# Moving the branch outputs to a third-major layout and overlapping their reload and hi/lo split with the last gate and ya products

A Trainium2 kernel in raw Bass, reviewed for correctness before it was run.

## The reference

~~~python
import jax, jax.numpy as jnp
from jax import lax
import numpy as np
D_MODEL = 1024
BATCH = 1
SEQ = 1024
DEPTH = 1
DEC_BATCH = 8
DEC_SEQ = 16
PAST_LEN = 256
CHUNK = 64
QBLK = 128
H_A = 8
DH_A = 64
FOX_W = H_A * DH_A
H_B = 4
DK_B = 128
DV_B = 256
GLA_K = H_B * DK_B
GLA_V = H_B * DV_B
GLA_RANK = 16
GLA_TAU = 16
D_FF = 2816
CONV_W = 3
PLE_DIM = 256
LN_EPS = 1e-5
ALPHA = (2 * DEPTH) ** 0.25
BETA = (8 * DEPTH) ** -0.25
IN_SIZES = (FOX_W, FOX_W, FOX_W, H_A, GLA_K, GLA_K, GLA_V, GLA_V, GLA_RANK, D_MODEL, D_MODEL)
D_IN = FOX_W * 3 + H_A + GLA_K * 2 + GLA_V * 2 + GLA_RANK + D_MODEL * 2
kernel_name = "fox_gla_convffn_deepnorm_stream_step"
def _split_points():
    pts, acc = [], 0
    for s in IN_SIZES[:-1]:
        acc += s
        pts.append(acc)
    return pts
def layer_norm(x, g, b):
    xf = x.astype(jnp.float32)
    mu = jnp.mean(xf, axis=-1, keepdims=True)
    var = jnp.mean(jnp.square(xf - mu), axis=-1, keepdims=True)
    y = (xf - mu) * lax.rsqrt(var + LN_EPS) * g.astype(jnp.float32) + b.astype(jnp.float32)
    return y.astype(x.dtype)
def fox_attend(q, k, v, cq, ck, q_pos, k_pos):
    s = jnp.einsum('bqhd,bkhd->bhqk', q, k).astype(jnp.float32) * (DH_A ** -0.5)
    s = s + jnp.transpose(cq, (0, 2, 1))[..., :, None] - jnp.transpose(ck, (0, 2, 1))[..., None, :]
    mask = k_pos[None, :] <= q_pos[:, None]
    s = jnp.where(mask, s, -jnp.inf)
    p = jax.nn.softmax(s, axis=-1)
    return jnp.einsum('bhqk,bkhd->bqhd', p.astype(v.dtype), v)
def fox_mixer(q, k, v, logf, past):
    T = q.shape[1]
    if past is None:
        c = jnp.cumsum(logf, axis=1)
        outs = []
        for i in range(T // QBLK):
            lo, hi = i * QBLK, (i + 1) * QBLK
            outs.append(fox_attend(q[:, lo:hi], k[:, :hi], v[:, :hi], c[:, lo:hi], c[:, :hi],
                                   jnp.arange(lo, hi), jnp.arange(hi)))
        return jnp.concatenate(outs, axis=1)
    past_k, past_v, past_logf = past
    P = past_k.shape[1]
    k_all = jnp.concatenate([past_k.astype(k.dtype), k], axis=1)
    v_all = jnp.concatenate([past_v.astype(v.dtype), v], axis=1)
    c = jnp.cumsum(jnp.concatenate([past_logf.astype(jnp.float32), logf], axis=1), axis=1)
    return fox_attend(q, k_all, v_all, c[:, P:], c, P + jnp.arange(T), jnp.arange(P + T))
def gla_block(S, inp):
    q, k, v, la = inp
    L = q.shape[2]
    b = jnp.cumsum(la, axis=2)
    tri = jnp.tril(jnp.ones((L, L), dtype=bool))
    diff = b[:, :, :, None, :] - b[:, :, None, :, :]
    decay = jnp.exp(jnp.where(tri[:, :, None], diff, -jnp.inf))
    a = jnp.einsum('bhtc,bhtsc,bhsc->bhts', q, decay, k)
    o = jnp.einsum('bhts,bhsv->bhtv', a, v) + jnp.einsum('bhtc,bhcv->bhtv', q * jnp.exp(b), S)
    b_last = b[:, :, -1:, :]
    S_new = jnp.exp(b_last[:, :, 0, :])[..., None] * S + jnp.einsum('bhsc,bhsv->bhcv', k * jnp.exp(b_last - b), v)
    return S_new, o
def gla_mixer(q, k, v, la, S0):
    B, T, H, _ = q.shape
    L = min(CHUNK, T)
    n = T // L
    def to_blocks(a):
        return a.astype(jnp.float32).reshape(B, n, L, H, a.shape[-1]).transpose(1, 0, 3, 2, 4)
    S_fin, o = lax.scan(gla_block, S0.astype(jnp.float32), (to_blocks(q), to_blocks(k), to_blocks(v), to_blocks(la)))
    o = o.transpose(1, 0, 3, 2, 4).reshape(B, T, H, v.shape[-1])
    return o, S_fin
def trunk_layer(x, p, fox_past, gla_S0, conv_prev,
                w_in, b_fgate, w_a2, b_a2, g_gla, w_a_out, w_b_out, w_o, ln1_g, ln1_b,
                w_up, conv_w, conv_b, w_down, ln2_g, ln2_b, w_pl, w_plg, ln3_g, ln3_b):
    B, T, _ = x.shape
    proj = x @ w_in
    qa, ka, va, fa, qb, kb, vb, rb, a1, ga, gb = jnp.split(proj, _split_points(), axis=-1)
    qa = qa.reshape(B, T, H_A, DH_A)
    ka = ka.reshape(B, T, H_A, DH_A)
    va = va.reshape(B, T, H_A, DH_A)
    logf = jax.nn.log_sigmoid((fa + b_fgate).astype(jnp.float32))
    oa = fox_mixer(qa, ka, va, logf, fox_past)
    ya = oa.reshape(B, T, FOX_W) @ w_a_out
    la = jax.nn.log_sigmoid((a1 @ w_a2 + b_a2).astype(jnp.float32)) / GLA_TAU
    ob, S_fin = gla_mixer(qb.reshape(B, T, H_B, DK_B) * (DK_B ** -0.5), kb.reshape(B, T, H_B, DK_B),
                          vb.reshape(B, T, H_B, DV_B), la.reshape(B, T, H_B, DK_B), gla_S0)
    ob = ob * lax.rsqrt(jnp.mean(jnp.square(ob), axis=-1, keepdims=True) + LN_EPS) \
        * g_gla.astype(jnp.float32).reshape(H_B, DV_B)
    yb = (ob.astype(x.dtype) * jax.nn.silu(rb.reshape(B, T, H_B, DV_B))).reshape(B, T, GLA_V) @ w_b_out
    merged = jax.nn.sigmoid(ga) * ya + jax.nn.sigmoid(gb) * yb
    x1 = layer_norm(ALPHA * x + merged @ w_o, ln1_g, ln1_b)
    up = x1 @ w_up
    ext = jnp.concatenate([conv_prev.astype(up.dtype), up], axis=1)
    conv = conv_b + sum(conv_w[j] * ext[:, j:j + T] for j in range(CONV_W))
    conv_new = ext[:, T:]
    val, gate = jnp.split(conv, 2, axis=-1)
    ffn = (val * jax.nn.gelu(gate)) @ w_down
    x2 = layer_norm(ALPHA * x1 + ffn, ln2_g, ln2_b)
    e = (p @ w_pl) * jax.nn.sigmoid(x2 @ w_plg)
    y = layer_norm(ALPHA * x2 + e, ln3_g, ln3_b)
    return y, ka, va, logf.astype(x.dtype), S_fin.astype(x.dtype), conv_new
def setup_inputs(seed: int = 0) -> dict:
    key = jax.random.key(seed)
    ks = jax.random.split(key, 32)
    def nrm(k, shape, scale):
        return jax.random.normal(k, shape, jnp.float32) * scale
    D = D_MODEL
    return {
        "x_prompt": nrm(ks[0], (BATCH, SEQ, D), 1.0),
        "x_sample": nrm(ks[1], (DEC_BATCH, DEC_SEQ, D), 1.0),
        "cache_fox_k": nrm(ks[2], (DEPTH, DEC_BATCH, PAST_LEN, H_A, DH_A), 1.0),
        "cache_fox_v": nrm(ks[3], (DEPTH, DEC_BATCH, PAST_LEN, H_A, DH_A), 1.0),
        "cache_fox_logf": jax.nn.log_sigmoid(nrm(ks[4], (DEPTH, DEC_BATCH, PAST_LEN, H_A), 1.0) + 3.0),
        "state_gla": nrm(ks[5], (DEPTH, DEC_BATCH, H_B, DK_B, DV_B), 0.1),
        "cache_ffn_conv": nrm(ks[6], (DEPTH, DEC_BATCH, CONV_W - 1, 2 * D_FF), 1.0),
        "p_prompt": nrm(ks[7], (DEPTH, BATCH, SEQ, PLE_DIM), 1.0),
        "p_sample": nrm(ks[8], (DEPTH, DEC_BATCH, DEC_SEQ, PLE_DIM), 1.0),
        "w_in": nrm(ks[9], (DEPTH, D, D_IN), D ** -0.5),
        "b_fgate": jax.random.uniform(ks[10], (DEPTH, H_A), jnp.float32, 1.0, 4.0),
        "w_a2": nrm(ks[11], (DEPTH, GLA_RANK, GLA_K), GLA_RANK ** -0.5),
        "b_a2": nrm(ks[12], (DEPTH, GLA_K), 0.1),
        "g_gla": 1.0 + nrm(ks[13], (DEPTH, GLA_V), 0.05),
        "w_a_out": nrm(ks[14], (DEPTH, FOX_W, D), FOX_W ** -0.5),
        "w_b_out": nrm(ks[15], (DEPTH, GLA_V, D), GLA_V ** -0.5),
        "w_o": nrm(ks[16], (DEPTH, D, D), D ** -0.5 * BETA),
        "ln1_g": 1.0 + nrm(ks[17], (DEPTH, D), 0.05),
        "ln1_b": nrm(ks[18], (DEPTH, D), 0.02),
        "w_up": nrm(ks[19], (DEPTH, D, 2 * D_FF), D ** -0.5),
        "conv_w": nrm(ks[20], (DEPTH, CONV_W, 2 * D_FF), CONV_W ** -0.5),
        "conv_b": nrm(ks[21], (DEPTH, 2 * D_FF), 0.02),
        "w_down": nrm(ks[22], (DEPTH, D_FF, D), D_FF ** -0.5 * BETA),
        "ln2_g": 1.0 + nrm(ks[23], (DEPTH, D), 0.05),
        "ln2_b": nrm(ks[24], (DEPTH, D), 0.02),
        "w_pl": nrm(ks[25], (DEPTH, PLE_DIM, D), PLE_DIM ** -0.5 * BETA),
        "w_plg": nrm(ks[26], (DEPTH, D, D), D ** -0.5),
        "ln3_g": 1.0 + nrm(ks[27], (DEPTH, D), 0.05),
        "ln3_b": nrm(ks[28], (DEPTH, D), 0.02),
    }
def reference(x_prompt, x_sample, cache_fox_k, cache_fox_v, cache_fox_logf, state_gla, cache_ffn_conv,
              p_prompt, p_sample, w_in, b_fgate, w_a2, b_a2, g_gla, w_a_out, w_b_out, w_o, ln1_g, ln1_b,
              w_up, conv_w, conv_b, w_down, ln2_g, ln2_b, w_pl, w_plg, ln3_g, ln3_b):
    hp, hs = x_prompt, x_sample
    kp_l, vp_l, fp_l, sp_l, cp_l = [], [], [], [], []
    ks_l, vs_l, fs_l, ss_l, cs_l = [], [], [], [], []
    for i in range(DEPTH):
        lp = (w_in[i], b_fgate[i], w_a2[i], b_a2[i], g_gla[i], w_a_out[i], w_b_out[i], w_o[i],
              ln1_g[i], ln1_b[i], w_up[i], conv_w[i], conv_b[i], w_down[i], ln2_g[i], ln2_b[i],
              w_pl[i], w_plg[i], ln3_g[i], ln3_b[i])
        S0_p = jnp.zeros((hp.shape[0], H_B, DK_B, DV_B), jnp.float32)
        conv0_p = jnp.zeros((hp.shape[0], CONV_W - 1, 2 * D_FF), hp.dtype)
        hp, kp, vp, fp, sp, cp = trunk_layer(hp, p_prompt[i], None, S0_p, conv0_p, *lp)
        hs, k_s, v_s, f_s, s_s, c_s = trunk_layer(
            hs, p_sample[i], (cache_fox_k[i], cache_fox_v[i], cache_fox_logf[i]),
            state_gla[i], cache_ffn_conv[i], *lp)
        kp_l.append(kp); vp_l.append(vp); fp_l.append(fp); sp_l.append(sp); cp_l.append(cp)
        ks_l.append(k_s); vs_l.append(v_s); fs_l.append(f_s); ss_l.append(s_s); cs_l.append(c_s)
    return (hp, hs,
            jnp.stack(kp_l), jnp.stack(vp_l), jnp.stack(fp_l), jnp.stack(sp_l), jnp.stack(cp_l),
            jnp.stack(ks_l), jnp.stack(vs_l), jnp.stack(fs_l), jnp.stack(ss_l), jnp.stack(cs_l))
_drawn_inputs = setup_inputs
def setup_inputs(seed=0):
    import zlib
    import numpy as np
    out = dict(_drawn_inputs(seed))
    spreads = {}
    factors = {'cache_fox_logf': 6.366,
     'state_gla': 3.613,
     'g_gla': 6.581,
     'ln1_b': 2.852,
     'conv_b': 6.448,
     'ln2_b': 2.945,
     'ln3_b': 2.741}
    for name, (base, spread) in spreads.items():
        noise = np.random.default_rng([zlib.crc32(name.encode()), seed]).standard_normal(out[name].shape)
        drawn = base * np.exp(spread * noise) if base else spread * noise
        out[name] = __import__('jax').numpy.asarray(drawn.astype(out[name].dtype))
    for name, factor in factors.items():
        out[name] = (out[name] * factor).astype(out[name].dtype)
    return out
~~~

## The kernel before

This version passed the check below.

Parts that the change does not touch are left out, as marked.

~~~python
from contextlib import ExitStack
import numpy as np
import concourse.bass as bass
from concourse import mybir
F32 = mybir.dt.float32
F32R = mybir.dt.float32r
U32 = mybir.dt.uint32
ALU = mybir.AluOpType
ACT = mybir.ActivationFunctionType
AX = mybir.AxisListType
P = 128
D = 1024
KT = D // P
SEQ, DEC_B, DEC_T = 1024, 8, 16
PAST = 256
T = SEQ + DEC_B * DEC_T
NP = SEQ // P
NT = T // P
THIRD = T // 3
H_A, DH = 8, 64
H_B, DK, DV = 4, 128, 256
RANK, TAU = 16, 16
D_FF, PLE = 2816, 256
NC_FF = D_FF // P
LN_EPS = 1e-5
ALPHA = 2.0 ** 0.25
NEG = -1e30
O_Q, O_K, O_V, O_F = 0, 512, 1024, 1536
O_QB, O_KB, O_VB, O_RB = 1544, 2056, 2568, 3592
O_A1, O_GA, O_GB = 4616, 4632, 5656
HALVES = [64, 32, 16, 8, 4, 2, 1]
W_SLOTS = 4
C_ID = 0
C_LEV = C_ID + P
C_CAUSAL = C_LEV + 7 * P
C_NEG1 = C_CAUSAL + P
C_NHALF = C_NEG1 + 1
C_BM = C_NHALF + 1
C_ONE = C_BM + DEC_B
C_KEEP = C_ONE + 1
C_OMASK = C_KEEP + 5
C_WIN = C_OMASK + H_A * DH
C_HS16 = C_WIN + 240
C_TSEL = C_HS16 + P
C_SCAN = C_TSEL + DEC_T
C_ALL = C_SCAN + T
# ... lines 47 to 67 left out
def build(nc, x_prompt, x_sample, cache_fox_k, cache_fox_v, cache_fox_logf, state_gla, cache_ffn_conv,
# ... lines 69 to 72 left out
    with ctx:
        def sem(name):
            return ctx.enter_context(nc.semaphore(name))
        M_ALL = 53200
        W_F = H_A + RANK
        W_VF = 2 * P + W_F
        SB_BASE = (nc.sbuf_base + 31) // 32 * 32
        sb = ctx.enter_context(nc.sbuf_tensor("sb", [P, M_ALL], F32))
        ps = ctx.enter_context(nc.psum_tensor("ps", [P, 4, 1024], F32))
# ... lines 82 to 97 left out
        e = place(e, ("ring", W_SLOTS * 1024), ("ringh", W_SLOTS * 1024))
        e = place(e, ("R1", 9216), ("R2", 9216), ("R3", 9216), ("R4", 9216))
        off["R5"] = e
        place(off["R1"], ("xh", 9216), ("xl", 9216))
        place(off["R3"], ("early", 4608), ("qT", 4608), ("kT", 4608), ("va", 4608))
        place(off["early"], ("vfr", KT * W_VF), ("vfh", KT * W_VF), ("lfp", 128))
        place(off["early"], ("kst", 2048))
        place(off["early"], ("kp0", 1024), ("kp1", 1024), ("kp2", 1024), ("kp3", 1024), ("ost", 512))
        CV_A = 35
# ... lines 107 to 113 left out
        assert e <= M_ALL, e
        place(off["R1"], ("qq0", SEQ), ("kk0", SEQ), ("qc0", SEQ), ("qq1", SEQ), ("kk1", SEQ), ("qc1", SEQ),
              ("qc2", SEQ), ("kc2", SEQ), ("e0", 1024))
        place(off["R2"], ("kc0", SEQ), ("qhi", SEQ), ("khi", SEQ), ("kc1", SEQ), ("qq2", SEQ), ("kk2", SEQ),
# ... lines 118 to 123 left out
        for i, name in enumerate(("qq0", "kk0", "qc0", "kc0")):
            off[f"vp{i + 4}"] = off[name]
        place(off["ring"] + 2048, ("vp0", 1024), ("vp1", 1024))
        place(off["ringh"] + 2048, ("vp2", 1024), ("vp3", 1024))
        for i in range(2):
            place(off["qT"] + (2 + i) * T, (f"qbd{i}", 656), (f"sN{i}", P))
        e = place(off["R3"], ("qb", 1152), ("kb", 1152), ("zb", 1152), ("b", 1152), ("X", 2 * 1152),
                  ("ks", 1152), ("AT", 1152), ("vb", 2304), ("St", 768), ("S0", 2048), ("ktok", 1024),
                  ("ksm", 1024), ("qsm", 1152), ("on", 768), ("scan", 1152), ("a1T", 1152), ("wa2", 512),
                  ("sq", 256), ("obT", 2304))
        off["qs"] = off["zb"]
        assert e <= M_ALL, e
        off["gate_a"], off["gate_b"] = off["R3"], off["R4"]
        off["oal"], off["oah"] = off["R5"], off["R1"]
        off["obl"] = off["R2"]
        off["obh0"], off["obh1"] = off["R1"] + 4608, off["R1"]
        off["mh"], off["ml"] = off["gate_b"], off["gate_a"]
        off["x1"] = off["R1"]
        place(off["R5"], ("wol0", 4096), ("g1", 1024))
        off["woh0"] = off["ringh"]
        place(off["R2"], ("wol1", 4096), ("woh1", 4096), ("b1", 1024))
        off["x1h"], off["x1l"] = off["mh"], off["ml"]
        place(off["R2"], ("hh", 2304), ("hl", 2304), ("wdr", 2048), ("wdh", 2048))
        e = place(off["R5"], ("U", 2344), ("y", 2344), ("cn", 72), ("cno", 256))
        assert e <= M_ALL, e
        off["plgr"], off["plgh"] = off["x1h"], off["x1l"]
        off["plr"], off["plh"] = off["ring"], off["ringh"]
        place(off["ring"] + 2048, ("g2", 1024), ("b2", 1024))
        place(off["ringh"] + 2048, ("g3", 1024), ("b3", 1024))
        off["pps0"], off["pps1"] = off["x1h"] + 8192, off["x1l"] + 8192
        place(off["R5"], ("pps2", 1024), ("z3", 3072))
# ... lines 155 to 178 left out
        scanm = at(off["scan"], T)
        xh, xl = rounded("x_hi", off["xh"], 3, KT, THIRD), rounded("x_lo", off["xl"], 3, KT, THIRD)
        def x_tile(x, n):
            return x[:, n // 3, :, n % 3 * P:(n % 3 + 1) * P]
# ... lines 183 to 195 left out
        X_BUFS = 7
# ... lines 197 to 217 left out
        E = [named(f"e{i}", off[f"e{i}"], 1024) for i in range(3)]
        PL = [rounded(f"p_lo{i}", off[f"e{i}"], 1024) for i in range(3)]
        PH = [rounded(f"p_hi{i}", off[f"ph{i}"], 1024) for i in range(3)]
        VH = [rounded(f"v_hi{i}", off["vset"] + 1040 * i, NP, DH + 1) for i in range(2)]
        VL = [rounded(f"v_lo{i}", off["vset"] + 1040 * i + 520, NP, DH + 1) for i in range(2)]
# ... lines 223 to 233 left out
        sP, sPT, om = at(off["sP"], 2, 384), at(off["sPT"], 2, 384), at(off["om"], 2, 512)
        qb, kb, zb, b16, qs = (at(off[n], T) for n in ("qb", "kb", "zb", "b", "qs"))
        X = at(off["X"], 2, T)
        ks = at(off["ks"], T)
        AT = at(off["AT"], T)
        vb, St = at(off["vb"], NT, DV), at(off["St"], 3, DV)
        S0 = at(off["S0"], DEC_B, DV)
        ktok, ksm = at(off["ktok"], NP, P), at(off["ksm"], DEC_B, P)
        qsm = at(off["qsm"], 1152)
        on = at(off["on"], 3, DV)
        a1T = at(off["a1T"], T)[32:32 + RANK]
        a1s = at(off["negCs"], T)[32:32 + RANK]
        wa2 = at(off["wa2"], 512)[32:32 + RANK]
        sq = at(off["sq"], 256)
        obT = at(off["obT"], 2, T)
        oar, oah, oal = named("oa_raw", off["oal"], 4, T), rounded("oa_hi", off["oah"], 4, T), rounded("oa_lo", off["oal"], 4, T)
        obr, obl = named("ob_raw", off["obl"], KT, T), rounded("ob_lo", off["obl"], KT, T)
        obh = [rounded("ob_hi0", off["obh0"], 4, T), rounded("ob_hi1", off["obh1"], 4, T)]
        gate_a, gate_b = named("gate_a", off["gate_a"], KT, T), named("gate_b", off["gate_b"], KT, T)
        mh, ml = rounded("merged_hi", off["mh"], KT, T), rounded("merged_lo", off["ml"], KT, T)
        wor = [named(f"wo_raw{c}", off[f"wol{c}"], KT, 512) for c in range(2)]
        woh = [rounded(f"wo_hi{c}", off[f"woh{c}"], KT, 512) for c in range(2)]
        wol = [rounded(f"wo_lo{c}", off[f"wol{c}"], KT, 512) for c in range(2)]
        x1 = at(off["x1"], NT, D)
        x1h, x1l = rounded("x1_hi", off["x1h"], KT, T), rounded("x1_lo", off["x1l"], KT, T)
        g1, b1 = at(off["g1"], D), at(off["b1"], D)
        oa_out = nc.dram_tensor("branch_a", (P, 4, T), F32).ap()
        rs_out = nc.dram_tensor("row_sums", (H_A, SEQ), F32).ap()
        ri_out = nc.dram_tensor("row_scales", (H_A, SEQ), F32).ap()
        ob_out = nc.dram_tensor("branch_b", (P, H_B, 2, T), F32).ap()
        rawu = named("up_raw", off["ring"], 2, 2, KT * P).rearrange("p e v (k c) -> p e v k c", k=KT)
        wuh = rounded("up_hi", off["ringh"], 2, 2, KT * P).rearrange("p e v (k c) -> p e v k c", k=KT)
        wul = rounded("up_lo", off["ring"], 2, 2, KT * P).rearrange("p e v (k c) -> p e v k c", k=KT)
# ... lines 267 to 283 left out
        turn = {}
        def take(pe, key):
            n = len(turn)
            turn[key] = n
            if n >= 4:
                pe.wait_ge(free[n % 4], n // 4)
            return ps[:, n % 4, :]
        def filled(key):
            return full[turn[key] % 4]
        def drained(key):
            return free[turn[key] % 4]
        def count(key):
            return turn[key] // 4 + 1
        def product(eng, key):
            eng.wait_ge(filled(key), count(key))
            return ps[:, turn[key] % 4, :]
        def copied(eng, *keys):
# ... lines 301 to 320 left out
        DOWN_AFTER = [range(0), range(0), range(0, 5), range(5, 11), range(11, 18), range(0)]
# ... lines 322 to 332 left out
        chunks = []
        def w_cols(w, c0, kt=KT):
            return w[0].rearrange("(k p) n -> p k n", p=P)[:, :, c0:c0 + P], kt
        for j in range(4):
# ... lines 337 to 348 left out
        GATES = [("ga", 0), ("ga", 1), ("gb", 0), ("gb", 1)] + [(n, j) for j in range(2, KT) for n in ("ga", "gb")]
# ... lines 350 to 358 left out
        UP_ROUND = sum(1 for c in chunks if c[0][0] not in ("uv", "ug")) // W_SLOTS
# ... lines 360 to 362 left out
        FILL_AT = [-1, 0, 1, 2, 4, 6]
# ... lines 364 to 372 left out
        FIRST_UP = UP_ROUND * W_SLOTS
# ... lines 374 to 475 left out
        WO_ORDER = [(0, n) for n in range(4)] + [x for n in range(5) for x in ((1, n), (0, n + 4))] \
# ... lines 477 to 480 left out
        ROWS = [(i, c, min((i + 1) * P, c + 512)) for i in range(NP) for c in range(0, (i + 1) * P, 512)]
        NR = len(ROWS)
        SLOTS = [[(j, max(c, j * P), c + 512) for j in (k, k + 1)] for c in (0, 512) for k in range(0, (c + 512) // P, 2)]
        NS = len(SLOTS)
        SLOT_N = [sum(b - a for _, a, b in parts) for parts in SLOTS]
        NT_S = H_A * NS
        KR, KC = 66, 98
        LAST = NC_FF - 1
        PRE = 3
        PLG_DVE = [0, 1, KT - 1]
        PLG_POOL = list(range(2, KT - 1))
        def p_loaded(eng, n):
            eng.wait_ge(s_kp[n % 3], 32 + 16 * (n // 3 + 1))
        QB_EARLY = {DEC_B: 2, DEC_B + 1: 1}
# ... lines 495 to 502 left out
        def _(pe):
            mm, tr = pe.matmul, pe.transpose
            def chain(out, pairs):
                for n, (l, r) in enumerate(pairs):
                    m = mm(out, l, r, start=(n == 0), stop=(n == len(pairs) - 1))
                return m
            def split_chain(out, w, x, kt=KT):
                pairs = []
                for k in range(kt):
                    pairs += split3(w[0][:, k, :], w[1][:, k, :], x[0](k), x[1](k))
                return chain(out, pairs)
            def thirds(key, chunk, x, kt=KT, lhs=None, first=None, only=range(3)):
                w = weights(pe, chunk) if lhs is None else lhs
                for g in only:
                    if first is not None and key[-1] == 0:
                        pe.wait_ge(s_ol2, first + 4 * g)
                    o = take(pe, (*key, g))
                    split_chain(o[0:w[0].shape[-1], 0:THIRD], w, [lambda k, a=a: a(k, g) for a in x], kt)\
                        .then_inc(filled((*key, g)), 1)
                if chunk is not None:
                    w_last[chunk] = (*key, only[-1])
            def pair_tile(o, chunk, n):
                s0 = w_index[chunk] % W_SLOTS
                pairs = []
                for k in range(KT):
                    pairs += split3(x_tile(xh, n)[:, k, :], x_tile(xl, n)[:, k, :], ringh[:, s0:s0 + 2, k, :], ringl[:, s0:s0 + 2, k, :])
                return chain(o[:, 0:2 * P], pairs)
            def turn_x(key, n, x):
                o = take(pe, (key, n))
                for k in range(KT):
                    m = tr(o[:, k * P:(k + 1) * P], x[:, k * P:(k + 1) * P], ident)
                m.then_inc(filled((key, n)), 1)
            def third_of(a):
                return lambda k, g: a[:, k, g * THIRD:(g + 1) * THIRD]
            x_parts = [lambda k, g, a=a: a[:, g, k, :] for a in (xh, xl)]
            def turn_in(*tiles):
                for n in tiles:
                    pe.wait_ge(s_xt[n], 16)
                    turn_x("xT", n, xs[:, n % X_BUFS, :])
            def qa(j, g):
                thirds(("qa", j), ("qa", j), x_parts, only=(g,))
            def x_third(g):
                copied(pe, *[("xT", n) for n in range(3 * g, 3 * g + 3)])
# ... lines 546 to 589 left out
            def turn_k(n):
# ... lines 591 to 593 left out
                for j in range(4):
                    m = tr(o[:, j * P:(j + 1) * P], kT[:, j, n * P:(n + 1) * P], ident)
                m.then_inc(filled(("kt", n)), 1)
            for q in range(2):
                weights(pe, ("va", 2 * q + 1))
# ... lines 599 to 747 left out
            for h in range(H_B):
# ... lines 749 to 786 left out
                def fill(n):
                    for name, i, g in fillers(h, n):
                        thirds((name, i), (name, i), x_parts, only=(g,))
                fill(-1)
                copied(pe, ("kst", h, 0), ("kst", h, 1), *[("lv", h, 7, g) for g in range(2)],
# ... lines 792 to 799 left out
                for n in range(NP):
                    o = take(pe, ("u", h, n))
                    mm(o[:, 0:DV], ktok[:, n, :], vb[:, n, :], start=True, stop=True).then_inc(filled(("u", h, n)), 1)
                    t = slice(n * P, (n + 1) * P)
                    pairs = [(AT[:, t], vb[:, n, :])]
                    if n > 0:
# ... lines 806 to 811 left out
                    fill(n)
                pe.wait_ge(s_s0, 16 * (h + 1))
                pe.wait_ge(s_qsm, h + 1)
                o = take(pe, ("o", h, NP))
                chain(o[:, 0:DV], [(AT[:, SEQ:T], vb[:, NP, :])]
                      + [(qsm[:, b * P:(b + 1) * P], S0[:, b, :]) for b in range(DEC_B)])\
                    .then_inc(filled(("o", h, NP)), 1)
                turn_out(NP - 2)
                for c in range(4):
                    o = take(pe, ("us", h, c))
                    for b in range(2):
                        m = mm(o[:, b * DV:(b + 1) * DV], ksm[:, 2 * c + b, :], vb[:, NP, :], start=True, stop=True)
                    m.then_inc(filled(("us", h, c)), 1)
                    if c < 2:
                        turn_out(NP - 1 + c)
            for name, j in GATES[2:]:
                thirds((name, j), (name, j), x_parts)
            for j in range(KT):
                thirds(("ya", j), ("ya", j), [third_of(oah), third_of(oal)], kt=4, first=4)
            for j in range(KT):
                thirds(("yb", j), ("yb", j), [lambda k, g: third_of(obh[k // 4])(k % 4, g), third_of(obl)],
                       first=20)
            def turn_x1(n):
                pe.wait_ge(s_x1, n + 1)
                o = take(pe, ("x1T", n))
                for k in range(KT):
                    m = tr(o[:, k * P:(k + 1) * P], x1[:, n, k * P:(k + 1) * P], ident)
                m.then_inc(filled(("x1T", n)), 1)
            for c, n in WO_ORDER:
                if c == 0 and n % 3 == 0:
                    pe.wait_ge(s_mt, 3 * (KT - 1) + n // 3 + 1)
                t = slice(n * P, (n + 1) * P)
                o = take(pe, ("wo", c, n))
                for k in range(KT):
                    if n == 0 and k % 2 == 0:
                        pe.wait_ge(s_wol, 4 * c + k // 2 + 1)
                    for i, (a, b) in enumerate(split3(mh[:, k, t], ml[:, k, t], woh[c][:, k, :], wol[c][:, k, :])):
# ... lines 849 to 853 left out
            def up(j, d, v, g):
# ... lines 855 to 859 left out
                b, n = up_use(j, d, v, g)
                t = slice(g * THIRD, (g + 1) * THIRD)
                if 6 * d + 3 * v + g >= 4:
                    pe.wait_ge(up_free[b], n)
                pairs = []
                for k in range(KT):
                    pairs += split3(wuh[:, d % 2, v, k, :], wul[:, d % 2, v, k, :], x1h[:, k, t], x1l[:, k, t])
                chain(bank[:, b, 0:THIRD], pairs).then_inc(up_full[b], 1)
            def new_columns(j, d):
                pe.wait_ge(s_cg, 4 * j + 2 * d + 4)
# ... lines 870 to 999 left out
        def _(act):
# ... lines 1001 to 1005 left out
            def copy(out, in_, scale=1.0):
                return act.activation(out, in_, ACT.Copy, scale=scale)
            def split_hi(*names):
                for n in names:
                    if n < FIRST_UP:
# ... lines 1011 to 1019 left out
                        kt = chunks[n][2]
                        copy(ringh[:, n % W_SLOTS, 0:kt], ring[:, n % W_SLOTS, 0:kt]).then_inc(s_rh, 1)
            def x_hi(key, *tiles):
                for n in tiles:
                    o = product(act, (key, n))
                    copy(x_tile(xh, n), o.rearrange("p (k t) -> p k t", k=KT)).then_inc(s_xh1, 1)
            def qa(j, g):
                o = product(act, ("qa", j, g))
                copy(qT[:, j, g * THIRD:(g + 1) * THIRD], o[:, 0:THIRD], DH ** -0.5).then_inc(drained(("qa", j, g)), 1)
            x_hi("xT", 0)
            split_hi(0)
# ... lines 1031 to 1163 left out
            def qb_third(h, g):
                o = product(act, ("qb", h, g))
                copy(qb[:, g * THIRD:(g + 1) * THIRD], o[:, 0:THIRD], DK ** -0.5).then_inc(drained(("qb", h, g)), 1)
            def gate_third(name, j, g):
                o = product(act, (name, j, g))
                act.activation({"ga": gate_a, "gb": gate_b}[name][:, j, g * THIRD:(g + 1) * THIRD], o[:, 0:THIRD], ACT.Sigmoid)\
# ... lines 1170 to 1184 left out
            for h in range(H_B):
# ... lines 1186 to 1210 left out
                for c in range(2):
                    if h:
                        act.wait_ge(s_obs, 16 * h)
                    for g in range(3):
                        o = product(act, ("rb", h, c, g))
                        act.activation(obT[:, c, g * THIRD:(g + 1) * THIRD], o[:, 0:THIRD], ACT.Silu)\
                            .then_inc(drained(("rb", h, c, g)), 1)
                    split_hi(m + 5 + c)
                for n in range(NT):
                    if n < 7:
# ... lines 1221 to 1224 left out
                    copy(vb[:, n, :], o[:, 0:DV]).then_inc(drained(("vb", h, n)), 1)
                split_hi(m + 7, m + 8)
                def fill(n):
                    for name, i, g in fillers(h, n):
                        if name == "qb":
                            qb_third(i, g)
                        if name == "ga":
                            gate_third(name, i, g)
                            if g == 2:
                                split_hi(w_index[(name, i)] + 3)
                fill(-1)
                for n in range(NT):
                    o = product(act, ("o", h, n))
                    if n:
                        act.wait_ge(s_ssq, NT * h + n)
                    act.activation(sq, o[:, 0:DV], ACT.Square, accum_out=ss[:, n:n + 1]).then_inc(s_ssq, 1)
                    act.wait_ge(s_rst, NT * h + n + 1)
                    if n >= 3:
                        past_pe(act, ("ot", h, n - 3))
                    act.activation(on[:, n % 3, :], o[:, 0:DV], ACT.Copy, scale=rstd[:, n:n + 1])\
                        .then_inc(drained(("o", h, n)), 1)
                    fill(n)
            act.wait_ge(s_ost, 32 * H_B)
            for name, j in GATES[2:]:
                for g in range(3):
                    gate_third(name, j, g)
                split_hi(w_index[(name, j)] + 3)
            act.wait_ge(s_oai, 16)
            past_pe(act, ("gb", KT - 1, 2))
            for g in range(3):
                for k in range(4):
                    t = slice(g * THIRD, (g + 1) * THIRD)
                    copy(oah[:, k, t], oar[:, k, t]).then_inc(s_oh, 1)
            for j in range(KT):
                past_pe(act, ("ya", j, 2))
                split_hi(w_index[("ya", j)] + 3)
                if j == 3:
                    act.wait_ge(s_obi, 64)
                if j >= 4:
                    copy(obh[0][:, j - 4, :], obr[:, j - 4, :]).then_inc(s_oh, 1)
            for g in range(3):
                for k in range(4):
                    t = slice(g * THIRD, (g + 1) * THIRD)
                    copy(obh[1][:, k, t], obr[:, k + 4, t]).then_inc(s_oh, 1)
            for j in range(KT):
                for g in range(3):
                    n = 3 * j + g
                    act.wait_ge(s_mr, n + 1)
                    t = slice(g * THIRD, (g + 1) * THIRD)
                    copy(mh[:, j, t], gate_a[:, j, t]).then_inc(s_mh, 1)
                split_hi(w_index[("yb", j)] + 3)
                if j >= 4:
                    i = w_index[("yb", j)] % W_SLOTS
                    act.wait_ge(s_wo[0], 16)
                    past_pe(act, w_last[("yb", j)])
                    copy(woh[0][:, 2 * i:2 * i + 2, :], wor[0][:, 2 * i:2 * i + 2, :]).then_inc(s_woh, 1)
            act.wait_ge(s_wo[1], 16)
            for i in range(4):
                copy(woh[1][:, 2 * i:2 * i + 2, :], wor[1][:, 2 * i:2 * i + 2, :]).then_inc(s_woh, 1)
# ... lines 1284 to 1305 left out
            def halves(j, d):
                more = d != NC_FF - 1
                for v in range(2):
                    act.wait_ge(s_cg, 4 * j + 2 * d + v + 1)
                    u = U[:, v, :]
                    for g in range(3):
# ... lines 1312 to 1316 left out
                        if g < 2:
                            copy(u[:, 2 + g * THIRD:2 + (g + 1) * THIRD], bank[:, b, 0:THIRD]).then_inc(up_free[b], 1)
                        else:
                            copy(u[:, 2 + 2 * THIRD:2 + SEQ], bank[:, b, 0:SEQ - 2 * THIRD])
                            copy(u[:, 2 + SEQ:146 + SEQ].rearrange("p (b t) -> p b t", t=18)[:, :, 2:18],
                                 bank[:, b, SEQ - 2 * THIRD:THIRD].rearrange("p (b t) -> p b t", t=16)).then_inc(up_free[b], 1)
                    if v == 0:
                        if more:
# ... lines 1325 to 1378 left out
        def _(dve):
# ... lines 1380 to 1384 left out
            def stt(out, in0, scalar, in1, op0, op1):
                return dve.scalar_tensor_tensor(out=out, in0=in0, scalar=scalar, in1=in1, op0=op0, op1=op1)
            def rows(ap, n, w):
                return ap.rearrange("p (n w) -> p n w", w=w)[:, 0:n]
            def split_lo(*names):
                for n in names:
                    if n < FIRST_UP:
# ... lines 1392 to 1399 left out
            turned = [0]
            def x_lo(key, *tiles):
                for n in tiles:
                    turned[0] += 1
                    o = product(dve, (key, n))
                    dve.wait_ge(s_xh1, turned[0])
                    dve.tensor_tensor(x_tile(xl, n), o.rearrange("p (k t) -> p k t", k=KT), x_tile(xh, n).bitcast(F32),
                                      ALU.subtract).then_inc(drained((key, n)), 1)
            x_lo("xT", 0)
            split_lo(0)
# ... lines 1410 to 1427 left out
            for j in range(4):
                for g in range(3):
                    o = product(dve, ("ka", j, g))
                    dve.tensor_copy(kT[:, j, g * THIRD:(g + 1) * THIRD], o[:, 0:THIRD]).then_inc(drained(("ka", j, g)), 1)
                split_lo(*((7,), (8,), (9,), (10,))[j])
            split_lo(11)
# ... lines 1434 to 1453 left out
            for n in range(NT):
                o = product(dve, ("kt", n))
                if n >= 4:
                    dve.wait_ge(s_ok[n % 4], 16 * (n // 4))
                dve.tensor_copy(kst[:, n % 4, :], o[:, 0:512]).then_inc(drained(("kt", n)), 1)
            def qk_lo(j):
                past_pe(dve, ("kt", NT - 1), ("kt", NT - 2), ("kt", NT - 3), ("kt", NT - 4))
# ... lines 1461 to 1557 left out
            def kb_third(h, g):
                o = product(dve, ("kb", h, g))
                dve.tensor_copy(kb[:, g * THIRD:(g + 1) * THIRD], o[:, 0:THIRD]).then_inc(drained(("kb", h, g)), 1)
            for h in range(H_B):
                m = 12 + 6 * h
# ... lines 1563 to 1601 left out
                def level_take(l):
# ... lines 1603 to 1606 left out
                    dve.copy_predicated(rows(AT[:, 0:SEQ], NP, P), mask.rearrange("p (a t) -> p a t", a=1).to_broadcast([P, NP, P]),
                                        rows(o, NP, P)).then_inc(drained(("lv", h, l, 0)), 1)
                    if l >= 3:
                        o = product(dve, ("lv", h, l, 1))
# ... lines 1611 to 1615 left out
                o = product(dve, ("kst", h, 0))
                dve.tensor_copy(ktok, rows(o, NP, P)).then_inc(drained(("kst", h, 0)), 1)
                o = product(dve, ("kst", h, 1))
                dve.tensor_tensor(ksm, o[:, 0:P].rearrange("p (a t) -> p a t", a=1).to_broadcast([P, DEC_B, P]),
# ... lines 1620 to 1623 left out
                for l in range(8):
# ... lines 1625 to 1629 left out
                    if l == 1:
                        split_lo(m + 6)
                def out_turned(n):
                    o = product(dve, ("ot", h, n))
# ... lines 1634 to 1637 left out
                for n in range(NP):
# ... lines 1639 to 1651 left out
                    if n == 0:
                        split_lo(m + 7)
                    if n == 1:
                        split_lo(m + 8)
                    for name, i, g in fillers(h, n):
                        if name == "kb":
                            kb_third(i, g)
                        if (name, g) == ("ga", 2):
                            split_lo(w_index[(name, i)] + 3)
                out_turned(NP - 2)
                past_pe(dve, ("o", h, NP))
                for c in range(4):
                    o = product(dve, ("us", h, c))
                    for b in range(2):
                        v = S0[:, 2 * c + b, :]
                        ins = stt(v, v, dl[:, 8 + 2 * c + b:9 + 2 * c + b], o[:, b * DV:(b + 1) * DV], ALU.mult, ALU.add)
                    ins.then_inc(drained(("us", h, c)), 1)
                    if c < 2:
                        out_turned(NP - 1 + c)
            for key in GATES[2:]:
                split_lo(w_index[key] + 3)
            def branch_lo(i, lo, raw, hi):
                dve.wait_ge(s_oh, i + 1)
                dve.tensor_tensor(lo, raw, hi.bitcast(F32), ALU.subtract).then_inc(s_ol2, 1)
            for g in range(3):
                for k in range(4):
                    t = slice(g * THIRD, (g + 1) * THIRD)
                    branch_lo(4 * g + k, oal[:, k, t], oar[:, k, t], oah[:, k, t])
            for j in range(KT):
                for g in range(3):
                    o = product(dve, ("ya", j, g))
                    copied(dve, ("ga", j, g))
                    v = gate_a[:, j, g * THIRD:(g + 1) * THIRD]
                    dve.tensor_tensor(v, o[:, 0:THIRD], v, ALU.mult).then_inc(drained(("ya", j, g)), 1)
                split_lo(w_index[("ya", j)] + 3)
                if j >= 4:
                    branch_lo(8 + j, obl[:, j - 4, :], obr[:, j - 4, :], obh[0][:, j - 4, :])
            for g in range(3):
                for k in range(4):
                    t = slice(g * THIRD, (g + 1) * THIRD)
                    branch_lo(16 + 4 * g + k, obl[:, 4 + k, t], obr[:, 4 + k, t], obh[1][:, k, t])
            def merged_lo(n):
                j, t = n // 3, slice(n % 3 * THIRD, (n % 3 + 1) * THIRD)
                dve.wait_ge(s_mh, n + 1)
                dve.tensor_tensor(ml[:, j, t], gate_a[:, j, t], mh[:, j, t].bitcast(F32), ALU.subtract).then_inc(s_mt, 1)
            def wo_lo(q, c, i):
                dve.wait_ge(s_woh, q + 1)
                k = slice(2 * i, 2 * i + 2)
                dve.tensor_tensor(wol[c][:, k, :], wor[c][:, k, :], woh[c][:, k, :].bitcast(F32), ALU.subtract).then_inc(s_wol, 1)
            for j in range(KT):
                for g in range(3):
                    o = product(dve, ("yb", j, g))
                    copied(dve, ("gb", j, g))
                    v = gate_b[:, j, g * THIRD:(g + 1) * THIRD]
                    dve.tensor_tensor(v, o[:, 0:THIRD], v, ALU.mult).then_inc(drained(("yb", j, g)), 1)
                    if 3 * j + g >= 1:
                        merged_lo(3 * j + g - 1)
                split_lo(w_index[("yb", j)] + 3)
                if j >= 5:
                    wo_lo(j - 5, 0, w_index[("yb", j - 1)] % W_SLOTS)
            merged_lo(3 * KT - 1)
            wo_lo(3, 0, w_index[("yb", KT - 1)] % W_SLOTS)
            norms = [0]
            def stats(z):
# ... lines 1716 to 1725 left out
            def normed(z, out, gain, bias):
                q = (norms[0] - 1) % 4
                dve.wait_ge(s_var, norms[0])
                link(stt(z, z, mv[:, q, 0:1], gain, ALU.subtract, ALU.mult))
                dve.wait_ge(s_rst, NT * H_B + norms[0])
                return stt(out, z, lrs[:, q:q + 1], bias, ALU.mult, ALU.add)
            def x1_lo(n):
# ... lines 1733 to 1745 left out
            def x1_scaled(n):
                dve.wait_ge(s_rst, NT * H_B + n + 1)
                dve.wait_ge(s_mx, NR * H_A + n + 1)
                scaled(x1[:, n, :], n % 4, b1).then_inc(s_x1, 1)
# ... lines 1750 to 1797 left out
            def halves(j, d):
# ... lines 1799 to 1829 left out
                dve.tensor_tensor(rows(hl[:, e, SEQ:T], DEC_B, DEC_T), rows(y[:, 0, SEQ + 2:SEQ + 146], DEC_B, 18)[:, :, 0:DEC_T],
                                  rows(hh[:, e, SEQ:T].bitcast(F32), DEC_B, DEC_T), ALU.subtract).then_inc(s_hl, 1)
            dve.wait_ge(s_xa, NT)
            in_pairs(dve, halves)
# ... lines 1834 to 1839 left out
            def scale(z, i, bias):
                dve.wait_ge(s_rst, NT * H_B + i + 1)
                dve.wait_ge(s_mx, NR * H_A + i + 1)
                return scaled(z, i % 4, bias)
# ... lines 1844 to 1918 left out
            centre(z, i, g3)
            dve.wait_ge(s_rst, NT * H_B + i + 1)
            dve.wait_ge(s_mx, NR * H_A + i + 1)
            for c in range(2):
# ... lines 1923 to 1925 left out
        def _(pool):
# ... lines 1927 to 2012 left out
            pool.memset(qsm, 0.0).then_inc(s_pool, 1)
            for h in range(H_B):
                if h:
                    pool.wait_ge(s_ost, 32 * h)
# ... lines 2017 to 2021 left out
                pool.tensor_copy(qsm.rearrange("p (b x) -> p b x", x=P + DEC_T)[:, :, 0:DEC_T],
                                 qs[:, SEQ:T].rearrange("p (b t) -> p b t", t=DEC_T)).then_inc(s_qsm, 1)
                for n in range(NT):
                    pool.wait_ge(s_ssq, NT * h + n + 1)
                    pool.tensor_scalar(ms[:, n:n + 1], ss[:, n:n + 1], 1.0 / DV, LN_EPS, ALU.mult, ALU.add).then_inc(s_msq, 1)
                    pool.wait_ge(s_msq, NT * h + n + 1)
                    pool.tensor_tensor(rstd[:, n:n + 1], ms[:, n:n + 1], nhalf, ALU.pow).then_inc(s_rst, 1)
                copied(pool, ("u", h, NP - 1))
                pool.dma_start(st_p[0, 0, h], St[:, NP % 3, :]).then_inc(s_ost, 16)
                copied(pool, *[("us", h, c) for c in range(4)])
                pool.dma_start(st_s[0].rearrange("b h c v -> h c b v")[h], S0).then_inc(s_ost, 16)
                copied(pool, *[("ot", h, n) for n in range(NT)])
                pool.dma_start(ob_out[:, h], obT).then_inc(s_obs, 16)
            pool.wait_ge(s_obs, 16 * H_B)
            pool.dma_start(oar, oa_out).then_inc(s_oai, 16)
            past_pe(pool, ("gb", KT - 1, 2))
            for h in range(H_B):
                pool.dma_start(obr[:, 2 * h:2 * h + 2, :], ob_out[:, h]).then_inc(s_obi, 16)
            for j in range(KT):
                for g in range(3):
                    t = slice(g * THIRD, (g + 1) * THIRD)
                    copied(pool, ("ya", j, g), ("yb", j, g))
                    pool.tensor_tensor(gate_a[:, j, t], gate_a[:, j, t], gate_b[:, j, t], ALU.add).then_inc(s_mr, 1)
            norms = [0]
            def row_rstd():
                i = norms[0]
                q = i % 4
                norms[0] += 1
                pool.wait_ge(s_var, i + 1)
                pool.tensor_scalar(lve[:, q:q + 1], mv[:, q, 1:2], LN_EPS, None, ALU.add).then_inc(s_msq, 1)
                pool.wait_ge(s_msq, NT * H_B + i + 1)
                pool.tensor_tensor(lrs[:, q:q + 1], lve[:, q:q + 1], nhalf, ALU.pow).then_inc(s_rst, 1)
            for n in range(NT):
# ... lines 2055 to 2102 left out
            for i in range(4):
                pool.wait_ge(s_ok[i], 16 * (NT // 4 + (i < NT % 4)))
            pool.wait_ge(s_ost, 32 * H_B)
            pool.wait_ge(s_ov, 32)
            pool.wait_ge(s_ol, 32)
# ... lines 2108 to 2294 left out
_INS = ["x_prompt", "x_sample", "cache_fox_k", "cache_fox_v", "cache_fox_logf", "state_gla", "cache_ffn_conv",
        "p_prompt", "p_sample", "w_in", "b_fgate", "w_a2", "b_a2", "g_gla", "w_a_out", "w_b_out", "w_o", "ln1_g",
        "ln1_b", "w_up", "conv_w", "conv_b", "w_down", "ln2_g", "ln2_b", "w_pl", "w_plg", "ln3_g", "ln3_b"]
_OUTS = [(1, SEQ, D), (DEC_B, DEC_T, D),
# ... lines 2299 to 2301 left out
def kernel(**inputs):
# ... lines 2303 to 2306 left out
    for name in _INS:
        a = np.ascontiguousarray(inputs[name])
        arrays[f"in_{name}"] = a
        args.append(nc.dram_tensor(f"in_{name}", a.shape, F32, kind="ExternalInput").ap())
    arrays["in_consts"] = shape_constants()
    args.append(nc.dram_tensor("in_consts", arrays["in_consts"].shape, F32, kind="ExternalInput").ap())
    for i, shape in enumerate(_OUTS):
        args.append(nc.dram_tensor(f"out_{i}", shape, F32, kind="ExternalOutput").ap())
# ... lines 2315 to 2318 left out
~~~

## The change

The tail of the gate phase and the start of the two output projections are re-pipelined by thirds of the token axis. The last three gate chunks and the last three `ya` chunks run third by third, so each third of `xh`, `xl` and later `oah` is released early. The hi and lo parts of branches a and b are then built in the freed space while TensorE continues. The reload of branch b becomes three DMAs, one per third, and ScalarE starts on each third when it arrives, so the products no longer wait for one long split.

~~~diff
--- before.py
+++ after.py
@@ -135,9 +135,9 @@
         assert e <= M_ALL, e
         off["gate_a"], off["gate_b"] = off["R3"], off["R4"]
         off["oal"], off["oah"] = off["R5"], off["R1"]
         off["obl"] = off["R2"]
-        off["obh0"], off["obh1"] = off["R1"] + 4608, off["R1"]
+        off["obh"] = off["R1"]
         off["mh"], off["ml"] = off["gate_b"], off["gate_a"]
         off["x1"] = off["R1"]
         place(off["R5"], ("wol0", 4096), ("g1", 1024))
         off["woh0"] = off["ringh"]
@@ -245,11 +245,12 @@
         a1s = at(off["negCs"], T)[32:32 + RANK]
         wa2 = at(off["wa2"], 512)[32:32 + RANK]
         sq = at(off["sq"], 256)
         obT = at(off["obT"], 2, T)
-        oar, oah, oal = named("oa_raw", off["oal"], 4, T), rounded("oa_hi", off["oah"], 4, T), rounded("oa_lo", off["oal"], 4, T)
-        obr, obl = named("ob_raw", off["obl"], KT, T), rounded("ob_lo", off["obl"], KT, T)
-        obh = [rounded("ob_hi0", off["obh0"], 4, T), rounded("ob_hi1", off["obh1"], 4, T)]
+        oar, oal = named("oa_raw", off["oal"], 4, T), rounded("oa_lo", off["oal"], 4, T)
+        oah = rounded("oa_hi", off["oah"], 3, KT, THIRD)
+        obr, obl = named("ob_raw", off["obl"], 3, KT, THIRD), rounded("ob_lo", off["obl"], 3, KT, THIRD)
+        obh = rounded("ob_hi", off["obh"], 3, KT, THIRD)
         gate_a, gate_b = named("gate_a", off["gate_a"], KT, T), named("gate_b", off["gate_b"], KT, T)
         mh, ml = rounded("merged_hi", off["mh"], KT, T), rounded("merged_lo", off["ml"], KT, T)
         wor = [named(f"wo_raw{c}", off[f"wol{c}"], KT, 512) for c in range(2)]
         woh = [rounded(f"wo_hi{c}", off[f"woh{c}"], KT, 512) for c in range(2)]
@@ -514,9 +515,9 @@
             def thirds(key, chunk, x, kt=KT, lhs=None, first=None, only=range(3)):
                 w = weights(pe, chunk) if lhs is None else lhs
                 for g in only:
                     if first is not None and key[-1] == 0:
-                        pe.wait_ge(s_ol2, first + 4 * g)
+                        pe.wait_ge(s_ol2, first[g])
                     o = take(pe, (*key, g))
                     split_chain(o[0:w[0].shape[-1], 0:THIRD], w, [lambda k, a=a: a(k, g) for a in x], kt)\
                         .then_inc(filled((*key, g)), 1)
                 if chunk is not None:
@@ -823,15 +824,22 @@
                         m = mm(o[:, b * DV:(b + 1) * DV], ksm[:, 2 * c + b, :], vb[:, NP, :], start=True, stop=True)
                     m.then_inc(filled(("us", h, c)), 1)
                     if c < 2:
                         turn_out(NP - 1 + c)
-            for name, j in GATES[2:]:
+            for name, j in GATES[2:-3]:
                 thirds((name, j), (name, j), x_parts)
+            for g in range(3):
+                for name, j in GATES[-3:]:
+                    thirds((name, j), (name, j), x_parts, only=(g,))
+            oa_parts = [lambda k, g: oah[:, g, k, :], third_of(oal)]
+            ob_parts = [lambda k, g: obh[:, g, (k + 4) % KT, :], lambda k, g: obl[:, g, k, :]]
+            for j in range(KT - 3):
+                thirds(("ya", j), ("ya", j), oa_parts, kt=4, first=[4, 12, 20])
+            for g in range(3):
+                for j in range(KT - 3, KT):
+                    thirds(("ya", j), ("ya", j), oa_parts, kt=4, only=(g,))
             for j in range(KT):
-                thirds(("ya", j), ("ya", j), [third_of(oah), third_of(oal)], kt=4, first=4)
-            for j in range(KT):
-                thirds(("yb", j), ("yb", j), [lambda k, g: third_of(obh[k // 4])(k % 4, g), third_of(obl)],
-                       first=20)
+                thirds(("yb", j), ("yb", j), ob_parts, first=[28, 32, 36])
             def turn_x1(n):
                 pe.wait_ge(s_x1, n + 1)
                 o = take(pe, ("x1T", n))
                 for k in range(KT):
@@ -1244,29 +1252,50 @@
                     act.activation(on[:, n % 3, :], o[:, 0:DV], ACT.Copy, scale=rstd[:, n:n + 1])\
                         .then_inc(drained(("o", h, n)), 1)
                     fill(n)
             act.wait_ge(s_ost, 32 * H_B)
-            for name, j in GATES[2:]:
+            for name, j in GATES[2:-3]:
                 for g in range(3):
                     gate_third(name, j, g)
                 split_hi(w_index[(name, j)] + 3)
+            def oa_hi(g):
+                past_pe(act, ("gb", KT - 1, g))
+                for k in range(4):
+                    copy(oah[:, g, k, :], oar[:, k, g * THIRD:(g + 1) * THIRD]).then_inc(s_oh, 1)
+            def ob_hi(g, rows):
+                for k in rows:
+                    copy(obh[:, g, (k + 4) % KT, :], obr[:, g, k, :]).then_inc(s_oh, 1)
+            ya, yb = w_index[("ya", 0)], w_index[("yb", 0)]
+            for i in range(3):
+                gate_third(*GATES[i - 3], 0)
+            split_hi(ya)
             act.wait_ge(s_oai, 16)
-            past_pe(act, ("gb", KT - 1, 2))
+            gate_third(*GATES[-3], 1)
+            oa_hi(0)
+            gate_third(*GATES[-2], 1)
+            act.wait_ge(s_obi, 16)
+            ob_hi(0, range(4))
+            gate_third(*GATES[-1], 1)
+            gate_third(*GATES[-3], 2)
+            oa_hi(1)
+            gate_third(*GATES[-2], 2)
+            act.wait_ge(s_obi, 32)
+            ob_hi(1, range(4))
+            split_hi(ya + 1)
+            gate_third(*GATES[-1], 2)
+            oa_hi(2)
+            split_hi(ya + 2)
+            for j in range(KT - 3):
+                past_pe(act, ("ya", j, 2))
+                split_hi(ya + j + 3)
+                if j == 1:
+                    act.wait_ge(s_obi, 48)
+                    ob_hi(2, range(4))
+            split_hi(yb)
             for g in range(3):
-                for k in range(4):
-                    t = slice(g * THIRD, (g + 1) * THIRD)
-                    copy(oah[:, k, t], oar[:, k, t]).then_inc(s_oh, 1)
-            for j in range(KT):
-                past_pe(act, ("ya", j, 2))
-                split_hi(w_index[("ya", j)] + 3)
-                if j == 3:
-                    act.wait_ge(s_obi, 64)
-                if j >= 4:
-                    copy(obh[0][:, j - 4, :], obr[:, j - 4, :]).then_inc(s_oh, 1)
-            for g in range(3):
-                for k in range(4):
-                    t = slice(g * THIRD, (g + 1) * THIRD)
-                    copy(obh[1][:, k, t], obr[:, k + 4, t]).then_inc(s_oh, 1)
+                past_pe(act, ("ya", KT - 1, g))
+                ob_hi(g, range(4, KT))
+            split_hi(yb + 1, yb + 2)
             for j in range(KT):
                 for g in range(3):
                     n = 3 * j + g
                     act.wait_ge(s_mr, n + 1)
@@ -1667,30 +1696,48 @@
                         ins = stt(v, v, dl[:, 8 + 2 * c + b:9 + 2 * c + b], o[:, b * DV:(b + 1) * DV], ALU.mult, ALU.add)
                     ins.then_inc(drained(("us", h, c)), 1)
                     if c < 2:
                         out_turned(NP - 1 + c)
-            for key in GATES[2:]:
+            for key in GATES[2:-3]:
                 split_lo(w_index[key] + 3)
-            def branch_lo(i, lo, raw, hi):
-                dve.wait_ge(s_oh, i + 1)
+            branch = [0]
+            def branch_lo(lo, raw, hi):
+                branch[0] += 1
+                dve.wait_ge(s_oh, branch[0])
                 dve.tensor_tensor(lo, raw, hi.bitcast(F32), ALU.subtract).then_inc(s_ol2, 1)
+            def oa_lo(g):
+                t = slice(g * THIRD, (g + 1) * THIRD)
+                for k in range(4):
+                    branch_lo(oal[:, k, t], oar[:, k, t], oah[:, g, k, :])
+            def ob_lo(g, rows):
+                for k in rows:
+                    branch_lo(obl[:, g, k, :], obr[:, g, k, :], obh[:, g, (k + 4) % KT, :])
+            def times_gate(j, g):
+                o = product(dve, ("ya", j, g))
+                copied(dve, ("ga", j, g))
+                v = gate_a[:, j, g * THIRD:(g + 1) * THIRD]
+                dve.tensor_tensor(v, o[:, 0:THIRD], v, ALU.mult).then_inc(drained(("ya", j, g)), 1)
+            ya, yb = w_index[("ya", 0)], w_index[("yb", 0)]
+            split_lo(ya)
+            oa_lo(0)
+            ob_lo(0, range(4))
+            oa_lo(1)
+            ob_lo(1, range(4))
+            split_lo(ya + 1)
+            oa_lo(2)
+            split_lo(ya + 2)
+            for j in range(KT - 3):
+                for g in range(3):
+                    times_gate(j, g)
+                split_lo(ya + j + 3)
+                if j == 1:
+                    ob_lo(2, range(4))
+            split_lo(yb)
             for g in range(3):
-                for k in range(4):
-                    t = slice(g * THIRD, (g + 1) * THIRD)
-                    branch_lo(4 * g + k, oal[:, k, t], oar[:, k, t], oah[:, k, t])
-            for j in range(KT):
-                for g in range(3):
-                    o = product(dve, ("ya", j, g))
-                    copied(dve, ("ga", j, g))
-                    v = gate_a[:, j, g * THIRD:(g + 1) * THIRD]
-                    dve.tensor_tensor(v, o[:, 0:THIRD], v, ALU.mult).then_inc(drained(("ya", j, g)), 1)
-                split_lo(w_index[("ya", j)] + 3)
-                if j >= 4:
-                    branch_lo(8 + j, obl[:, j - 4, :], obr[:, j - 4, :], obh[0][:, j - 4, :])
-            for g in range(3):
-                for k in range(4):
-                    t = slice(g * THIRD, (g + 1) * THIRD)
-                    branch_lo(16 + 4 * g + k, obl[:, 4 + k, t], obr[:, 4 + k, t], obh[1][:, k, t])
+                for j in range(KT - 3, KT):
+                    times_gate(j, g)
+                ob_lo(g, range(4, KT))
+            split_lo(yb + 1, yb + 2)
             def merged_lo(n):
                 j, t = n // 3, slice(n % 3 * THIRD, (n % 3 + 1) * THIRD)
                 dve.wait_ge(s_mh, n + 1)
                 dve.tensor_tensor(ml[:, j, t], gate_a[:, j, t], mh[:, j, t].bitcast(F32), ALU.subtract).then_inc(s_mt, 1)
@@ -2033,11 +2080,12 @@
                 copied(pool, *[("ot", h, n) for n in range(NT)])
                 pool.dma_start(ob_out[:, h], obT).then_inc(s_obs, 16)
             pool.wait_ge(s_obs, 16 * H_B)
             pool.dma_start(oar, oa_out).then_inc(s_oai, 16)
-            past_pe(pool, ("gb", KT - 1, 2))
-            for h in range(H_B):
-                pool.dma_start(obr[:, 2 * h:2 * h + 2, :], ob_out[:, h]).then_inc(s_obi, 16)
+            for g in range(3):
+                past_pe(pool, ("gb", KT - 1, g))
+                pool.dma_start(obr[:, g], ob_out.rearrange("p h c t -> p (h c) t")[:, :, g * THIRD:(g + 1) * THIRD])\
+                    .then_inc(s_obi, 16)
             for j in range(KT):
                 for g in range(3):
                     t = slice(g * THIRD, (g + 1) * THIRD)
                     copied(pool, ("ya", j, g), ("yb", j, g))
~~~

## The check

The check is the build for the chip, then a run in the instruction-level simulator with its race detector on. The run must end, and the outputs must be finite and agree with the reference within bounds. The ways it can end:

A. it passes
B. a data race: two accesses to the same memory (SBUF, PSUM or DRAM) that nothing orders, a PSUM bank conflict among them
C. a semaphore race: a wait that different increments can meet, or an increment or clear that is not ordered with a wait and can change what the wait sees
D. deadlock or hang: instructions wait on each other for ever, whether the build finds the cycle, the simulator stops, or the run times out
E. NaN or inf turns up in an output or on the way
F. wrong values: finite, but they differ from the reference by more than the check allows
G. a read of memory that was never written or still holds another tile's data, or an access out of bounds
H. the build refuses the kernel: no space, an operand or instruction that the hardware rules do not allow, or a check of the builder such as low-precision accumulation
I. the chip stops the program with an error

## The review, before the run

**Memory reuse in R1.** `oah` and `obh` now share `xh`'s shape, `3, KT, THIRD`. `oa_hi(g)` writes rows 0–3 of third g and `ob_hi(g, range(4))` writes rows 4–7. Both follow `past_pe(act, ("gb", KT - 1, g))`. `GATES[-3:]` is gb6, ga7, gb7 and runs with g outermost, so gb7 is the last reader of third g. Safe.

The later `ob_hi(g, range(4, KT))` overwrites `oah` rows 0–3 after `past_pe(act, ("ya", KT - 1, g))`. The last three `ya` chunks are also g-outer. DVE's reads of `oah` precede `ya` through `s_ol2`. Safe.

**R2.** `obr[:, g]` covers `xl`'s third g. Pool waits for gb7's product of that third, and has waited for `s_obs` 64 before reading `ob_out`. The source `p (h c) t` and the destination are both [128, 8, 384]. `obl` replaces `obr` in place, after ACT's read. Safe.

**Counts.** ACT raises `s_oh` in the order oa0 4, ob0 8, oa1 12, ob1 16, oa2 20, ob2 24, then 28, 32, 36. DVE's calls use the same order. PE's `first=[4, 12, 20]` and `first=[28, 32, 36]` match the resulting `s_ol2` values.

**Weight ring, four slots.** The shortened gate loop ends by splitting gb7. ya0 takes ga6's slot, ya1 gb6's, ya2 ga7's and ya3 gb7's; each split stands after its slot's last product. yb0 takes ya4's slot, and yb1 and yb2 wait for ya7's third 2. ACT and DVE split in the same order. `w_last` ends at third 2 for the g-outer chunks.

**Deadlock.** Number the nine last gate products t to t+8. PE's take of t+5 needs t+1 drained, t+6 needs t+2, t+7 needs t+3 and t+8 needs t+4. ACT drains each of these before it waits for something later. In the `ya` tail, (ya7, 0) needs only ya4's second product drained, which DVE has done before it waits for `s_oh` 25. No cycle found.

**Numerics.** For k in 0–7, `(k + 4) % KT` is used alike by the writer, DVE and PE. The same three split products are summed. No change found.

**Least trusted: `s_obi`.** Before, four DMAs raised it and the only wait was for the total, `act.wait_ge(s_obi, 64)`. Now three Pool DMAs each add 16 to the same semaphore, and ACT waits for 16, 32 and 48 in turn.

A wait for 16 identifies the first DMA only if the second cannot add to the count before the first has posted its full 16. Pool issues DMA 1 after `past_pe(pool, ("gb", KT - 1, 1))`. That product, t+5, needs only t+1 drained, and ACT drains t+1 (ga7, third 0) well before `act.wait_ge(s_obi, 16)`. Pool never waits for `s_obi` between the DMAs. DMA 2's product, t+8, needs t+4 drained, which ACT also does before that wait. All three DMAs may therefore be outstanding there.

The Trainium skill's DMA page (DMA: Bandwidth & Descriptors) says that DMAs on one queue do not complete in order, and that two in flight on one semaphore can pass an intermediate wait with mixed increments; it asks for one semaphore per slot in flight. DMA 1's increments can thus meet the wait meant for DMA 0, and `ob_hi(0, range(4))` would read `obr[:, 0]` before it landed. The wait for 32 has the same ambiguity with DMA 2; the wait for 48 is sound.

Typical timing hides this. A third of 1.5 MiB should land while PE does three more products, so values would likely be right. A detector that goes by ordering will still object. Elsewhere the kernel uses `s_xt[n]`, `s_kp[n % 3]` for the `pin` tiles and `s_wo[c]`, one semaphore per load in flight. The repair is three semaphores, each waited to 16.

The remaining doubt is whether the detector takes increments from one Pool queue as ordered.

Chances: A 19%, B 6%, C 67%, D 2%, E 1%, F 2%, G 1%, H 2%, I 0%.

Forecast: C.

## The result

The version failed with a semaphore race.

~~~text
SemaphoreRace: Pool (I-15873) increments semaphore 163:branch_b_in from 16 to 32 and is not ordered after Activation (I-12184)'s wait for it >= 16, which can be met by Pool (I-15871) (incremented it to 16) and also by this update: on hardware the wait may pass after either.
~~~

## The repair

A later version passed the same check. Against the failing version:

~~~diff
--- before.py
+++ after.py
@@ -2077,18 +2077,20 @@
                 pool.dma_start(st_p[0, 0, h], St[:, NP % 3, :]).then_inc(s_ost, 16)
                 copied(pool, *[("us", h, c) for c in range(4)])
                 pool.dma_start(st_s[0].rearrange("b h c v -> h c b v")[h], S0).then_inc(s_ost, 16)
                 copied(pool, *[("ot", h, n) for n in range(NT)])
                 pool.dma_start(ob_out[:, h], obT).then_inc(s_obs, 16)
             pool.wait_ge(s_obs, 16 * H_B)
             pool.dma_start(oar, oa_out).then_inc(s_oai, 16)
             for g in range(3):
                 past_pe(pool, ("gb", KT - 1, g))
+                if g:
+                    pool.wait_ge(s_obi, 16 * g)
                 pool.dma_start(obr[:, g], ob_out.rearrange("p h c t -> p (h c) t")[:, :, g * THIRD:(g + 1) * THIRD])\
                     .then_inc(s_obi, 16)
             for j in range(KT):
                 for g in range(3):
                     t = slice(g * THIRD, (g + 1) * THIRD)
                     copied(pool, ("ya", j, g), ("yb", j, g))
                     pool.tensor_tensor(gate_a[:, j, t], gate_a[:, j, t], gate_b[:, j, t], ALU.add).then_inc(s_mr, 1)
             norms = [0]
             def row_rstd():
~~~

## Why

Branch b is reloaded by three Pool DMAs that all raise one semaphore:

`pool.dma_start(obr[:, g], ob_out.rearrange("p h c t -> p (h c) t")[:, :, g * THIRD:(g + 1) * THIRD])\` with `.then_inc(s_obi, 16)`.

ScalarE consumes them one by one with `act.wait_ge(s_obi, 16)`, `act.wait_ge(s_obi, 32)` and `act.wait_ge(s_obi, 48)`. In the version before, four DMAs raised the semaphore and the only wait shown was for their total, 64, so no intermediate value is used in the code shown.

The message's `branch_b_in` fits `s_obi`: Pool steps it from 0 to 16 and from 16 to 32, and Activation waits for 16. The two increments are therefore those of the DMAs for g = 0 and g = 1.

Between these two DMAs the failing code had only `past_pe(pool, ("gb", KT - 1, g))`. That orders the second DMA after a TensorE product. It orders it neither after the first DMA's completion nor after ScalarE's wait.

ScalarE does not hold that product back either. Number the nine last gate products t to t+8, third by third. The gb7 product of third 1 is t+5, and with four PSUM buffers its take needs t+1 drained. ScalarE drains t+1 with the `GATES[-2]` product of third 0, before it reaches `act.wait_ge(s_obi, 16)`. By the same count t+8, which gates the third DMA, needs t+4 drained, and `gate_third(*GATES[-2], 1)` also stands before that wait.

So all three DMAs may be outstanding when ScalarE waits for 16. The second DMA's update can then help to meet the wait meant for the first, which is what the tool reports.

The repair is two lines inside the Pool loop:

`if g:` and `pool.wait_ge(s_obi, 16 * g)`.

Before g = 1 Pool waits for 16, and before g = 2 for 32. Each DMA now starts only when the previous one has posted its full increment. A count of 16 can come from the first DMA alone, and a count above 16 exists only after the first has landed.

The later DMA's increment is still not ordered after ScalarE's wait, and need not be: whichever update ScalarE sees, the first third is in place. The same holds for 32. The added waits are for Pool's own DMAs, so they close no cycle through another engine.

This cures the fault rather than silencing the check. At most one of these DMAs is now in flight on the semaphore.

The printed repair changes nothing else, and the later version passed. The third-major layouts, the `first` lists, the `(k + 4) % KT` rotation, the weight-ring order and the last `wait_ge(s_obi, 48)` therefore had no part in the failure.

The evidence leaves some things open. Only the wait for 16 was reported; that the wait for 32 would have been flagged next is inferred from the same structure. No run shows whether the failing version's values would have been wrong, nor what the serialised reloads cost in time. Three separate semaphores would also remove the ambiguity (not run).

## On a chip

Yes, it could do harm: the Trainium skill's page "DMA: Bandwidth & Descriptors" says that two DMAs in flight on one semaphore can let a wait pass before the earlier one has fully landed, and records stale reads on trn2 from that cause. Here ScalarE could build `obh` from parts of `obr[:, 0]` not yet loaded, and since `obl` lies at the same address as `obr`, late data could also overwrite lo parts already written. That this kernel would hit the window on a chip is not run.

## The review in hindsight

The review forecast C and named the failing semaphore and wait. The deciding step was the comparison of one total wait for 64 with three intermediate waits. The buffer count that followed showed that t+5 and t+8 can finish before ScalarE waits for 16, so nothing held the later DMAs back until that wait was met.

The doubt it left, "whether the detector takes increments from one Pool queue as ordered", is settled by the message: both updates come from Pool, and the tool still objects.

One remark was weaker than the rest: "Typical timing hides this" rested on no timing that was shown. "The repair is three semaphores" named one cure (not run); the repair that passed is another, which keeps one semaphore and has Pool wait between the DMAs.

## What to carry to other kernels

When one bulk load becomes several pieces that are consumed one at a time, look again at its completion semaphore: if nothing else raises it, a wait for the total needs every piece's full increment, while a wait for a part can be met by a mix of increments from several pieces in flight. For each intermediate wait, ask whether a later DMA on the same semaphore can be issued before the earlier one has posted its full 16; issue order on one queue does not answer that. Two cures to consider are a semaphore for each piece in flight, and an issuer that waits for the previous full count before it issues the next; with either, ask the same question again wherever a semaphore is reused.
